# A change to a kernel

A Trainium2 kernel in Tile. Each change is traced through the code before it is run; then its result is given, and at the end why.

## The inputs

From the reference program:

~~~python
D_MODEL = 1024
BATCH = 1
SEQ = 256
DEPTH = 2
GRID_W = 64
CTX_LEN = 256
RWKV_HEADS = 8
RWKV_HEAD_DIM = 64
RWKV_WIDTH = RWKV_HEADS * RWKV_HEAD_DIM
DECAY_LORA = 64
AAA_LORA = 64
GN_EPS = 64e-5
NA_HEADS = 8
NA_HEAD_DIM = 64
NA_WIDTH = NA_HEADS * NA_HEAD_DIM
NA_WIN_R = 8
NA_WIN_C = 16
DIFF_HEADS = 4
DIFF_QK_DIM = 64
DIFF_V_DIM = 2 * DIFF_QK_DIM
DIFF_WIDTH = DIFF_HEADS * DIFF_V_DIM
Q_BLOCK = 128
ROPE_THETA = 10000.0
SUBLN_EPS = 1e-5
N_BRANCH = 3
BRANCH_WIDTH = 512
RMS_EPS = 1e-6
NEG_INF = -1e30
RWKV_SHIFT_WIDTH = 3 * RWKV_WIDTH + 2 * DECAY_LORA + 2 * AAA_LORA
DIFF_QKV_WIDTH = 2 * (DIFF_HEADS * 2 * DIFF_QK_DIM) + DIFF_WIDTH
IN_SIZES = (RWKV_SHIFT_WIDTH, RWKV_WIDTH,
            3 * NA_WIDTH, NA_WIDTH,
            DIFF_QKV_WIDTH, DIFF_WIDTH,
            N_BRANCH * D_MODEL)
D_IN = sum(IN_SIZES)
kernel_name = "hybrid_rwkv7_natten_diffattn_parallel_block"
_drawn_inputs = setup_inputs
def setup_inputs(seed: int = 0) -> dict:
    key = jax.random.key(seed)
    ks = jax.random.split(key, 26)
    f32 = jnp.float32
    D, L = D_MODEL, DEPTH
    nrm = lambda k, shape, s: jax.random.normal(k, shape, f32) * s
    return {
        "x": nrm(ks[0], (BATCH, SEQ, D), 1.0),
        "c": nrm(ks[1], (BATCH, D), 1.0),
        "ctx": nrm(ks[2], (BATCH, CTX_LEN, D), 1.0),
        "c_ctx": nrm(ks[3], (D,), 1.0),
        "w_mod": nrm(ks[4], (L, D, 3 * D), 0.5 * D ** -0.5),
        "b_mod": nrm(ks[5], (L, 3 * D), 0.02),
        "g_pre": 1.0 + nrm(ks[6], (L, D), 0.05),
        "g_post": 1.0 + nrm(ks[7], (L, D), 0.05),
        "w_in": nrm(ks[8], (L, D, D_IN), D ** -0.5),
        "shift_mu": jax.random.uniform(ks[9], (L, 2, RWKV_SHIFT_WIDTH), f32, 0.0, 0.5),
        "k_k": 0.85 + nrm(ks[10], (L, RWKV_WIDTH), 0.05),
        "k_a": 1.0 + nrm(ks[11], (L, RWKV_WIDTH), 0.05),
        "r_k": nrm(ks[12], (L, RWKV_HEADS, RWKV_HEAD_DIM), 0.1),
        "w0": jax.random.uniform(ks[13], (L, 2, RWKV_WIDTH), f32, -6.0, -1.0),
        "w_up": nrm(ks[14], (L, 2, DECAY_LORA, RWKV_WIDTH), 0.1),
        "a0": nrm(ks[15], (L, 2, RWKV_WIDTH), 0.1),
        "a_up": nrm(ks[16], (L, 2, AAA_LORA, RWKV_WIDTH), 0.5 * AAA_LORA ** -0.5),
        "ln_x_g": 1.0 + nrm(ks[17], (L, RWKV_WIDTH), 0.05),
        "ln_x_b": nrm(ks[18], (L, RWKV_WIDTH), 0.02),
        "rpb": nrm(ks[19], (L, NA_HEADS, 2 * NA_WIN_R - 1, 2 * NA_WIN_C - 1), 0.1),
        "lam_q": nrm(ks[20], (L, 2, DIFF_QK_DIM), 0.1),
        "lam_k": nrm(ks[21], (L, 2, DIFF_QK_DIM), 0.1),
        "diff_subln": 1.0 + nrm(ks[22], (L, DIFF_V_DIM), 0.05),
        "w_branch": nrm(ks[23], (L, N_BRANCH, BRANCH_WIDTH, D), BRANCH_WIDTH ** -0.5),
        "w_out": nrm(ks[24], (L, D, D), D ** -0.5),
    }
def setup_inputs(seed=0):
    import zlib
    import numpy as np
    out = dict(_drawn_inputs(seed))
    spreads = {}
    factors = {'g_post': 2.711,
     'a0': 4.408,
     'ln_x_g': 3.565,
     'ln_x_b': 8.0,
     'rpb': 41.576,
     'lam_k': 4.978,
     'diff_subln': 5.38}
    for name, (base, spread) in spreads.items():
        noise = np.random.default_rng([zlib.crc32(name.encode()), seed]).standard_normal(out[name].shape)
        drawn = base * np.exp(spread * noise) if base else spread * noise
        out[name] = __import__('jax').numpy.asarray(drawn.astype(out[name].dtype))
    for name, factor in factors.items():
        out[name] = (out[name] * factor).astype(out[name].dtype)
    return out
~~~

## The kernel

This version passes the check below. Parts that the changes do not touch are left out, as marked.

~~~python
import math
from contextlib import ExitStack
import numpy as np
import concourse.bass as bass
import concourse.tile as tile
from concourse import mybir
from concourse._compat import with_exitstack
F32 = mybir.dt.float32
F32R = mybir.dt.float32r
I32 = mybir.dt.int32
AF = mybir.ActivationFunctionType
ALU = mybir.AluOpType
AX = mybir.AxisListType
PSUM = bass.MemoryType.PSUM
DRAM = bass.MemoryType.DRAM
L = 2
NX = 256
T = 512
# ... lines 19 to 44 left out
    same = p[:, None] // 64 == p[None] // 64
# ... lines 46 to 67 left out
def _layout(x, c, ctx, c_ctx, w_mod, b_mod, g_pre, g_post, w_in, shift_mu, k_k, k_a, r_k,
# ... lines 69 to 95 left out
    out["aup"] = A(a_up).reshape(L, 128, 512)
    ci = np.arange(64)
    cs = np.clip(ci - 8, 0, 48)
    ok = (ci[None] >= cs[:, None]) & (ci[None] < cs[:, None] + 16)
# ... lines 100 to 102 left out
    g = A(rpb)[:, :, dr[:, None, :, None], dc[None, :, None, :]]
    g = np.where(ok[None, None, None, :, None, :], g, np.float32(NEG))
    out["nb"] = g.reshape(L, 4, 2, 2, 128, 256).transpose(0, 3, 1, 4, 2, 5)
    out["cst"] = _constants()
    return {k: np.ascontiguousarray(v, dtype=np.float32) for k, v in out.items()}
NSLOT = 49
class K:
    def __init__(self, tc, io, out, dbg=None):
# ... lines 111 to 116 stand in the diff
    def small(self, w, dt=F32):
        self.n += 1
        return self.smp.tile([128, w], dt, tag=f"s{w}", name=f"s{self.n}")
    def ps(self, tag, shape=(128, 512)):
        self.n += 1
# ... lines 122 to 127 stand in the diff
        return self.nc.vector.tensor_reduce(out=out, in_=in_, axis=AX.X, op=op, **kw)
    def vtr(self, out, in_):
        return self.nc.vector.transpose(out=out, in_=in_)
    def tt(self, out, a, b, op, eng=None):
        return (eng or self.nc.vector).tensor_tensor(out=out, in0=a, in1=b, op=op)
    def ts(self, out, a, s1, s2=None, op0=ALU.mult, op1=None, eng=None):
        kw = dict(op1=op1) if op1 is not None else {}
        return (eng or self.nc.vector).tensor_scalar(out=out, in0=a, scalar1=s1, scalar2=s2, op0=op0, **kw)
    def stt(self, out, a, s, b, op0, op1):
        return self.nc.vector.scalar_tensor_tensor(out=out, in0=a, scalar=s, in1=b, op0=op0, op1=op1)
    def mm(self, out, lhsT, rhs, start=True, stop=True):
        return self.nc.tensor.matmul(out, lhsT=lhsT, rhs=rhs, start=start, stop=stop)
    def tr(self, out, in_):
        k = in_.shape[0]
        return self.nc.tensor.transpose(out, in_, self.ident[0:k, 0:k])
    def copyp(self, out, in_):
        return self.nc.gpsimd.tensor_scalar(out=out, in0=in_, scalar1=1.0, scalar2=None, op0=ALU.mult)
    def rsqrt(self, v, n, scale, eps, op=ALU.add, rows=128):
        a, y, t = self.small(n), self.small(n), self.small(n)
        self.ts(a, v, scale, eps, ALU.mult, op)
        self.ts(y.bitcast(I32), a.bitcast(I32), -0.5, float(0x5F3759DF), ALU.mult, ALU.add)
        self.ts(a, a, -0.5)
        for _ in range(3):
            self.tt(t, y, y, ALU.mult)
            self.tt(t, t, a, ALU.mult)
            self.stt(y, t, 1.5, y, ALU.add, ALU.mult)
        return y
# ... lines 155 to 161 stand in the diff
        h = self.wh.tile([128, 1024], F32R, tag="wh", name=f"wh{self.n}")
        lo = self.wh.tile([128, 1024], F32R, tag="wl", name=f"wl{self.n}")
        self.act(h, w)
        self.tt(lo, w, h.bitcast(F32), ALU.subtract)
        return (h.rearrange("p (a b) -> p a b", a=4), lo.rearrange("p (a b) -> p a b", a=4))
    def split_act(self, src, dhi, dlo, scale=None):
        if scale is None:
            self.act(dhi, src)
            self.tt(dlo, src, dhi.bitcast(F32), ALU.subtract)
        else:
            self.act(dhi, src, scale=scale)
            self.stt(dlo, src, scale, dhi.bitcast(F32), ALU.mult, ALU.subtract)
    def mm3(self, out, lh, rh, start, stop):
        self.mm(out, lh[0], rh[0], start, False)
        self.mm(out, lh[0], rh[1], False, False)
        self.mm(out, lh[1], rh[0], False, stop)
    def z_pair(self, l, c, c0, n):
        wi = self.io["wi"]
        p = [self.ps("z", (128, n)) for _ in range(2)]
        for kh in range(2):
            w = self.split(wi[l, c, kh])
            for j in range(2):
                for k in range(4):
# ... lines 185 to 190 stand in the diff
        p = [self.ps("z", (128, 2, 256)) for _ in range(2)]
        for kh in range(2):
            w = self.split(wi[l, c, kh])
            for t in range(4):
                for k in range(4):
# ... lines 196 to 201 stand in the diff
            else:
                self.cp(dst[t][:, off:off + 256], p[t // 2][:, t % 2, :])
    def params(self, l):
# ... lines 205 to 217 stand in the diff
        self.ts(d[:, 0:14], d[:, 0:14], -1.0, 1.0, ALU.mult, ALU.add)
        P["kkh"] = d[:, 14:18]
        self.ts(P["kkh"], P["kk"], 0.5)
        P["ka2"] = d[:, 18:22]
        self.ts(P["ka2"], P["ka"], 0.5)
        P["ka1"] = d[:, 22:26]
        self.ts(P["ka1"], P["ka"], -0.5, 1.0, ALU.mult, ALU.add)
        P["a0h"] = d[:, 26:34]
        self.ts(P["a0h"], P["a0"], 0.5)
# ... lines 227 to 233 stand in the diff
        e = d[:, 36:38]
        self.red(e, pr, ALU.add)
        self.act(e, e, AF.Exp)
        P["nlam"] = d[:, 38:39]
        self.tt(P["nlam"], d[:, 37:38], d[:, 36:37], ALU.subtract)
        self.ts(P["nlam"], P["nlam"], -li, None, ALU.add)
        return P
    def cvec(self):
# ... lines 242 to 269 stand in the diff
        for s in range(2):
# ... lines 271 to 279 stand in the diff
        for half in range(2):
            p = self.ps("b", (128, 2, 256))
            for j in range(2):
                r = 32 * (2 * half + j) + s
                self.mm(p[:, j, :], self.ident[:, r:r + 1].to_broadcast([128, 128]), P["gt"])
            self.act(G[half], p.rearrange("p a b -> p (a b)"))
        return G
    def pre(self, P, xs):
        hi = [self.slot(dt=F32R) for _ in range(8)]
        lo = [self.slot(dt=F32R) for _ in range(8)]
        ss = self.small(8)
# ... lines 291 to 305 left out
        for k in range(8):
# ... lines 307 to 310 left out
            for s in range(2):
                c = slice(256 * s, 256 * s + 256)
                self.ts(h[:, c], p[:, c], P["A"][:, s, k:k + 1], P["B"][:, s, k:k + 1], ALU.mult, ALU.add)
            self.split_act(h, hi[k], lo[k])
        self.h = (hi, lo)
    def shift(self, P, ps, j, n):
        o = self.slot((128, n))
        self.act(o, ps, AF.Copy, scale=P["mu1"][:, j:j + 1])
        o3, p3 = (a.rearrange("p (s t) -> p s t", t=256) for a in (o, ps))
# ... lines 320 to 354 stand in the diff
                r.append(o)
            lw.append(r)
        ssp = self.ps("b", (128, 2, 4, 2))
        for j in range(2):
            i = 2 * g + j
            sq = self.slot()
            self.act(sq, kS[j], AF.Square, scale=P["kk"][:, i:i + 1])
            for t in range(4):
                self.mm(ssp[:, j, t, :], sq[:, 128 * t:128 * t + 128], self.hsel)
        rn = self.rsqrt(ssp.rearrange("p a b c -> p (a b c)"), 16, 1.0, 1e-24, ALU.max)
        rn = rn.rearrange("p (a b c o) -> p a b c o", a=2, b=4, o=1)
        kkh = []
        for j in range(2):
            i = 2 * g + j
            o = self.slot()
            self.act(o, kS[j], AF.Copy, scale=P["kkh"][:, i:i + 1])
            p = self.ps("b")
            for t in range(4):
                b = self.slot((128, 2, 64))
                self.cp(b, rn[:, j, t].to_broadcast([128, 2, 64]))
# ... lines 375 to 385 stand in the diff
        nc = self.nc
        AR, BK, bv = [], [], []
        base = 256 if sg == 0 else 0
        sl = slice(base, base + 256)
        self.n += 1
        PC = self.par.tile([128, 4, 4], F32, tag="PC", bufs=2, name=f"PC{self.n}")
        for j in range(2):
            i = 2 * g + j
            La = self.ps("b", (128, 2, 256))
            for d in range(2):
                tri = self.trif if d == 0 else self.trib
                for t in range(2):
                    self.mm(La[:, d, 128 * t:128 * t + 128],
                            lw[d][1 - sg][:, t, 128 * j:128 * j + 128], tri)
            Pi = self.pi.tile([128, 2, 4, 65], F32, tag="pi", name=f"pi{self.n}_{j}")
# ... lines 401 to 407 stand in the diff
            for d in range(2):
                for q in range(2):
                    e = Pi[64 * q:64 * q + 64, d, :, 64 * (1 - d)]
                    self.cp(PC[64 * d:64 * d + 64, :, 2 * j + q], e if d == 0 else e[:, ::-1])
            th = self.slot((128, 2, 256))
            for d in range(2):
                p = self.ps("b", (128, 256))
                self.mm(p, P["aup"][64 * d:64 * d + 64, 128 * i:128 * i + 128],
                        la[64 * d:64 * d + 64, sl])
# ... lines 417 to 434 left out
            self.tt(ko, f4(kd), f4(Pv), ALU.mult)
            AR.append(ar)
            BK.append(bk)
            if wy:
                k0 = kd[:, 0, :]
                self.tt(k0, k0, kd[:, 1, :], ALU.add)
                self.stt(k0, rS[j][:, sl], P["rk"][:, i:i + 1], k0, ALU.mult, ALU.mult)
                p = self.ps("b", (128, 256))
                self.mm(p, self.ones, k0)
# ... lines 444 to 449 stand in the diff
        nc = self.nc
        base = 256 if sg == 0 else 0
        W = 128 if wy else 64
        UV = [self.slot((128, 2, 4, 64)) for _ in range(4)]
        p = self.ps("b", (128, 2, 256))
        for t in range(2):
            for j in range(2):
                self.tr(p[:, t, 128 * j:128 * j + 128], vS[j][:, base + 128 * t:base + 128 * t + 128])
# ... lines 458 to 467 left out
        for cp in range(2):
            for d in range(2):
                p = [self.ps("a", (128, 2, 2, W)) for _ in range(2)]
                for cc in range(2):
                    for j in range(2):
                        for q in range(2):
                            r = slice(64 * q, 64 * q + 64)
                            self.mm(p[q][:, cc, j, :], BK[d, j][r, 2 * cp + cc, :], AR[d, j][r, 2 * cp + cc, 0:W])
                m = self.maskf if d == 0 else self.maskb
                m = m[:, 0:W].rearrange("p (o w) -> p o w", o=1).to_broadcast([128, 4, W])
                for q in range(2):
# ... lines 479 to 484 stand in the diff
        for cp in range(2):
            for d in range(2):
# ... lines 487 to 493 left out
        X = self.inv.tile([128, 32, 32], F32, tag="X", bufs=2, name=f"X{self.n}")
        Tm = self.inv.tile([128, 32, 32], F32, tag="Tm", name=f"Tm{self.n}")
        self.vtr(X[0:64], Z[0:64])
# ... lines 497 to 509 stand in the diff
        self.vtr(RB, Tm.rearrange("p a b -> p b a"))
        T64 = self.T64[self.tflip]
# ... lines 512 to 523 left out
        for d in range(2):
            rs, ra = (slice(0, 32), slice(32, 64)) if d == 0 else (slice(96, 128), slice(64, 96))
            cs = slice(32, 64) if d == 0 else slice(0, 32)
            N = RB if d == 0 else RA
            for c in range(4):
                for h in range(4):
                    self.mm(QQ[ra, pack(h, c), :], sc(d, h, c)[rs, cs], N[rs, :, pack(h, c)])
# ... lines 531 to 533 left out
        EE = self.ps("a", (128, 16, 32))
        for d in range(2):
            rs, ra = (slice(0, 32), slice(32, 64)) if d == 0 else (slice(96, 128), slice(64, 96))
            R = RA if d == 0 else RB
            for k in range(16):
# ... lines 539 to 544 stand in the diff
                for cp in range(2):
                    for j in range(2):
                        src = AR[d, j][64 * hp:64 * hp + 64, 2 * cp:2 * cp + 2, 0:64]
# ... lines 548 to 557 left out
        Y = self.slot((128, 2, 4, 64)) if wy else None
# ... lines 559 to 562 left out
        for n in range(4):
# ... lines 564 to 601 left out
                Hn = self.st.tile([128, 4, 64], F32, tag="H", bufs=2, name=f"H{self.n}_{n}")
# ... lines 603 to 612 left out
            if wy:
# ... lines 614 to 618 left out
                for d in range(2):
                    c = cd[d]
                    r = slice(64 * (c % 2), 64 * (c % 2) + 64)
                    if n < 2:
                        if d:
                            self.act(Y[r, c // 2], yp[r])
                        else:
                            self.cp(Y[r, c // 2], yp[r])
# ... lines 627 to 632 stand in the diff
        Y3 = Y.rearrange("p t h i -> p (t h) i")
        mu = self.small(8)
        self.red(mu, Y3, ALU.add)
        self.ts(mu, mu, -1.0 / 64)
        yc = self.slot((128, 8, 64))
        self.tt(yc, Y3, mu.rearrange("p (a o) -> p a o", o=1).to_broadcast([128, 8, 64]), ALU.add)
        sq = self.slot((128, 8, 64))
        self.act(sq, yc, AF.Square)
# ... lines 641 to 645 left out
        base = 256 if sg == 0 else 0
        for j in range(2):
            i = 2 * g + j
            p = self.ps("b", (128, 256))
            for t in range(2):
                self.tr(p[:, 128 * t:128 * t + 128], y4[:, t, 128 * j:128 * j + 128])
            o = self.slot((128, 256))
            gt = self.gate_load(l, 0, i, base, 256)
# ... lines 654 to 691 stand in the diff
        if scale != 1.0:
            self.ts(m, m, scale)
# ... lines 694 to 712 stand in the diff
                    self.act(o, p[j])
# ... lines 714 to 729 stand in the diff
                PT[hp] = [self.slot((128, 2, 256)) for _ in range(2)]
                for qt in range(2):
                    s = self.ps("a")
                    self.mm(s, q[i][r, 128 * qt:128 * qt + 128], k[i][r, :])
                    self.tt(s[:, 0:256], s[:, 0:256], nb[qt][:, hp, :], ALU.add)
                    p, rd = self.softmax(s, 512)
                    self.ts(p, p, rd)
                    pt = self.ps("b", (128, 4, 128))
                    for t in range(4):
# ... lines 739 to 744 stand in the diff
                    PT[hp].append(self.slot((128, 2, 256)))
                    for qt in range(2):
                        s = self.ps("a", (128, 256))
                        self.mm(s, q[i][r, 256 + 128 * qt:384 + 128 * qt], k[i][r, 256:512])
                        p, rd = self.softmax(s, 256)
                        self.ts(p, p, rd)
                        pt = self.ps("b", (128, 2, 128))
# ... lines 752 to 757 stand in the diff
                    self.mm(o[64 * hp:64 * hp + 64, 0:256], v[t][:, 128 * i + 64 * hp:128 * i + 64 * hp + 64],
                            PT[hp][t // 2][:, t % 2], t == 0, t == 3)
            if not last:
                for t in range(2):
                    for hp in range(2):
                        self.mm(o[64 * hp:64 * hp + 64, 256:512],
                                v[2 + t][:, 128 * i + 64 * hp:128 * i + 64 * hp + 64],
                                PT[hp][2][:, t], t == 0, t == 1)
# ... lines 766 to 782 stand in the diff
                    rp = self.ps("b", (128, 256))
                    self.mm(rp, self.rot, o[:, 0:256])
                    t = self.slot((128, 256))
                    self.tt(t, rp, self.sin, ALU.mult)
# ... lines 787 to 796 stand in the diff
            nk, k0 = (4, 0) if qt < 2 else (2, 256)
            op = self.ps("cy"[qt % 2], (128, 4, 128))
            for h in range(4):
                pm = []
                for m in range(2):
                    r = slice(64 * m, 64 * m + 64)
                    s = self.ps("a", (128, 128 * nk))
                    self.mm(s, q[h][r, 128 * qt:128 * qt + 128], k[h][r, k0:512])
# ... lines 805 to 807 left out
                (p0, r0), (p1, _) = pm
                self.ts(p0, p0, r0)
                self.stt(p0, p1, c, p0, ALU.mult, ALU.add)
                pt = self.ps("b", (128, nk, 128))
                for t in range(nk):
                    self.tr(pt[:, t], p0[:, 128 * t:128 * t + 128])
                wt = self.slot((128, nk, 128))
                self.act(wt, pt)
# ... lines 816 to 821 stand in the diff
        ss = self.small(4 * nqt)
# ... lines 823 to 829 stand in the diff
        og = []
        for h in range(4):
            p = self.ps("b", (128, nq))
            for qt in range(nqt):
                self.tr(p[:, 128 * qt:128 * qt + 128], O[qt][:, h])
# ... lines 835 to 850 stand in the diff
                if acc[dt] is None:
                    acc[dt] = self.slot((128, nq))
                    self.stt(acc[dt], th, 1.0, p, ALU.add, ALU.mult)
# ... lines 854 to 859 stand in the diff
            hl = (self.slot((128, nq), F32R), self.slot((128, nq), F32R))
            self.split_act(acc[k], *hl, scale=0.25)
            s.append(hl)
        nt = nq // 128
        y = [[self.slot(), self.slot()] for _ in range(nt)]
        for c in range(4):
            ws = [self.split(self.io["wo"][l, c, kh]) for kh in range(2)]
            p = [self.ps("z", (128, 2, 256)) for _ in range(nt // 2)]
# ... lines 868 to 880 left out
    def residual(self, l, P, y, xsrc, last):
        nt = len(y)
        ss = self.small(2 * nt)
        for t in range(nt):
            for j in range(2):
                junk = self.slot()
                self.act(junk, y[t][j], AF.Square, accum_out=ss[:, 2 * t + j:2 * t + j + 1])
        s4 = self.small(nt)
        self.red(s4, ss.rearrange("p (t j) -> p t j", j=2), ALU.add)
        rs = self.rsqrt(s4, nt, 1.0 / 1024, RMS_EPS)
        xs = []
        for s in range(nt // 2):
            G = self.gate_rows(P, s)
            for t in (2 * s, 2 * s + 1):
# ... lines 895 to 908 stand in the diff
        tc, nc, io = self.tc, self.nc, self.io
        with ExitStack() as es:
            pool = lambda name, bufs, **kw: es.enter_context(tc.tile_pool(name=name, bufs=bufs, **kw))
            self.const = pool("const", 1)
            self.par = pool("par", 1)
            self.slab = pool("slab", NSLOT)
# ... lines 915 to 920 left out
            self.gs, self.gl = pool("gs", 2), pool("gl", 2)
# ... lines 922 to 924 left out
            self.gd = [[dr.tile([128, T], F32, tag=f"gd{l}_{i}", name=f"gd{l}_{i}") for i in range(12)] for l in range(L)]
            self.md = [[dr.tile([128, T], F32, tag=f"md{l}_{i}", name=f"md{l}_{i}") for i in range(24)] for l in range(L)]
# ... lines 927 to 970 stand in the diff
    arrays = _layout(**inputs)
    nc = _bacc.Bacc("TRN2", target_bir_lowering=False, num_devices=1)
    io = {k: nc.dram_tensor(f"in_{k}", v.shape, F32, kind="ExternalInput").ap() for k, v in arrays.items()}
    out = nc.dram_tensor("out_x", (NX, 1024), F32, kind="ExternalOutput").ap()
    with tile.TileContext(nc) as tc:
        K(tc, io, out).run()
    r = _run(nc, [{f"in_{k}": v for k, v in arrays.items()}], core_ids=[0])
    return r.results[0]["out_x"].reshape(1, NX, 1024)
~~~

## The check

Each version is built for the chip and then run in the instruction-level simulator with its race detector on. The run must end, and the outputs must be finite and agree with the reference within bounds. A version can fail by a data race, a semaphore race, a deadlock, NaN or inf, wrong values, a read of memory that it has not written, or a refusal by the build. The simulator fills memory that was never written with NaN and refuses most reads of bytes that still belong to an earlier tile. Tile gives a tile its slot at its first write; tiles of one tag take their slots in the order in which the code first writes them, while other ready work may be reordered; a deadlock over slots is found when the kernel is built.

## Change 1, to the kernel above

~~~diff
--- before.py
+++ after.py
@@ -111,6 +111,9 @@
         self.tc, self.nc, self.io, self.out = tc, tc.nc, io, out
         self.dbg = dbg or {}
         self.n = 0
+        self.have = {}
+        self.yl = (8, 4, 20, 5, 5, 2.5, 2, 4, 3)
+        self.prio = None
     def slot(self, shape=(128, 512), dt=F32):
         self.n += 1
         return self.slab.tile(list(shape), dt, tag="k", name=f"k{self.n}")
@@ -122,6 +125,12 @@
         return self.psp.tile(list(shape), F32, tag=tag, bufs=self.psb.get(tag, 2), name=f"{tag}{self.n}")
     def act(self, out, in_, func=AF.Copy, **kw):
         return self.nc.scalar.activation(out=out, in_=in_, func=func, **kw)
+    def dma(self, eng, out, in_):
+        return eng.dma_start(out=out, in_=in_)
+    def mset(self, eng, ap, v):
+        return eng.memset(ap, v)
+    def rcp(self, out, in_):
+        return self.nc.vector.reciprocal(out=out, in_=in_)
     def cp(self, out, in_):
         return self.nc.vector.tensor_copy(out, in_)
     def red(self, out, in_, op, **kw):
@@ -155,7 +164,7 @@
     def chunk(self, ap):
         self.n += 1
         w = self.wr.tile([128, 1024], F32, tag="wr", name=f"wr{self.n}")
-        self.nc.sync.dma_start(out=w, in_=ap.rearrange("p a b -> p (a b)"))
+        self.dma(self.nc.sync, w, ap.rearrange("p a b -> p (a b)"))
         return w
     def split(self, ap):
         w = self.chunk(ap)
@@ -185,6 +194,8 @@
                     kk = 4 * kh + k
                     self.mm3(p[j], [a[:, k, 128 * j:128 * j + 128] for a in w],
                              [h[kk][:, c0:c0 + n] for h in self.h], kk == 0, kk == 7)
+            if kh == 0:
+                yield n * 0.0102
         return p
     def z_tok(self, l, c, dst, off):
         wi = self.io["wi"]
@@ -196,6 +207,8 @@
                     kk = 4 * kh + k
                     self.mm3(p[t // 2][:, t % 2, :], [h[kk][:, 128 * t:128 * t + 128] for h in self.h],
                              [a[:, k, :] for a in w], kk == 0 and t % 2 == 0, kk == 7 and t % 2 == 1)
+            if kh == 0:
+                yield 5.2
         for t in range(4):
             if t % 2:
                 self.act(dst[t][:, off:off + 256], p[t // 2][:, t % 2, :])
@@ -205,13 +218,9 @@
         nc, io = self.nc, self.io
         P = {}
         pc = self.par.tile([128, NPC], F32, tag="pc", bufs=2, name=f"pc{l}")
-        nc.gpsimd.dma_start(out=pc, in_=io["pc"][l])
+        self.dma(nc.gpsimd, pc, io["pc"][l])
         for k, (a, b) in PCOL.items():
             P[k] = pc[:, a:b]
-        for nm, shp in (("wup", [65, 2, 512]), ("aup", [128, 512]), ("lam", [128, 256])):
-            t = self.par.tile(shp, F32, tag=nm, name=f"{nm}{l}")
-            nc.gpsimd.dma_start(out=t, in_=io[nm][l])
-            P[nm] = t
         d = self.par.tile([128, 64], F32, tag="dv", bufs=2, name=f"dv{l}")
         P["mu1"] = d[:, 0:14]
         self.tt(d[:, 0:14], P["mup"], P["mun"], ALU.add)
@@ -227,7 +236,8 @@
         li = 0.8 - 0.6 * math.exp(-0.3 * l)
         P["sub"] = d[:, 34:35]
         self.ts(P["sub"], P["subln"], 1.0 - li)
-        lam = P["lam"]
+        lam = self.slot((128, 256))
+        self.dma(nc.gpsimd, lam, io["lam"][l])
         pr = self.slot((128, 2, 64))
         self.tt(pr, lam[:, 0:128].rearrange("p (a b) -> p a b", a=2),
                 lam[:, 128:256].rearrange("p (a b) -> p a b", a=2), ALU.mult)
@@ -242,28 +252,28 @@
         c = self.const.tile([128, 8, 2], F32, tag="cv", name="cv")
         th = self.const.tile([128, 8, 2], F32, tag="cvt", name="cvt")
         self.cs = self.const.tile([128, 8, 16, 2], F32, tag="cs", name="cs")
-        self.nc.gpsimd.dma_start(out=c, in_=self.io["cv"])
+        self.dma(self.nc.gpsimd, c, self.io["cv"])
         self.act(th, c, AF.Tanh, scale=0.5)
         self.stt(th, th, 1.0, c, ALU.add, ALU.mult)
         self.ts(self.cs, th.rearrange("p k (o s) -> p k o s", o=1).to_broadcast([128, 8, 16, 2]), 0.5)
-    def mod(self, l, P):
-        io = self.io
-        rows = [self.slot(), self.slot()]
-        for i in range(2):
-            self.nc.gpsimd.dma_start(out=rows[i], in_=io["rows"][l, :, 512 * i:512 * i + 512])
-        mp1, mp2 = self.ps("b", (128, 2, 256)), self.ps("b", (128, 256))
-        for part in range(3):
-            for k in range(8):
-                w = self.chunk(io["wm"][l, part, k])
-                for g in range(4):
-                    o = mp1[32 * g:32 * g + 32, part, :] if part < 2 else mp2[32 * g:32 * g + 32, :]
-                    self.mm(o, self.cs[:, k].rearrange("p a b -> p (a b)"), w[:, 256 * g:256 * g + 256],
-                            k == 0, k == 7)
-        r1 = self.slot()
-        self.tt(r1, mp1.rearrange("p a b -> p (a b)"), rows[0], ALU.add)
-        tq = self.ps("b", (128, 4, 4, 32))
+    def mod_part(self, l, part, out):
+        for k in range(8):
+            w = self.chunk(self.io["wm"][l, part, k])
+            for g in range(4):
+                self.mm(out[32 * g:32 * g + 32, :], self.cs[:, k].rearrange("p a b -> p (a b)"),
+                        w[:, 256 * g:256 * g + 256], k == 0, k == 7)
+            if k % 4 == 3:
+                yield 2.0
+    def mod_rows(self, l, P):
+        row = self.slot()
+        self.dma(self.nc.gpsimd, row, self.io["rows"][l, :, 0:512])
+        mp = self.ps("z", (128, 2, 256))
+        for part in range(2):
+            yield from self.mod_part(l, part, mp[:, part, :])
+        self.tt(row, mp.rearrange("p a b -> p (a b)"), row, ALU.add)
+        tq = self.ps("z", (128, 4, 4, 32))
         for q in range(4):
-            self.tr(tq[:, q].rearrange("p a b -> p (a b)"), r1[:, 128 * q:128 * q + 128])
+            self.tr(tq[:, q].rearrange("p a b -> p (a b)"), row[:, 128 * q:128 * q + 128])
         A = self.par.tile([128, 2, 4, 2], F32, tag="mA", bufs=2, name=f"mA{l}")
         B = self.par.tile([128, 2, 4, 2], F32, tag="mB", bufs=2, name=f"mB{l}")
         gp = P["gpre"].rearrange("p (g q) -> p g q", q=2)
@@ -271,9 +281,14 @@
             self.stt(A[:, s], tq[:, 2:4, :, s].rearrange("p q g -> p g q"), 1.0, gp, ALU.add, ALU.mult)
             self.cp(B[:, s], tq[:, 0:2, :, s].rearrange("p q g -> p g q"))
         P["A"], P["B"] = A.rearrange("p s g q -> p s (g q)"), B.rearrange("p s g q -> p s (g q)")
+    def mod_gate(self, l, P):
+        row = self.slot()
+        self.dma(self.nc.gpsimd, row, self.io["rows"][l, :, 512:1024])
+        mp = self.ps("z", (128, 256))
+        yield from self.mod_part(l, 2, mp)
         gt = self.par.tile([128, 256], F32, tag="gt", bufs=2, name=f"gt{l}")
-        self.tt(gt, mp2, rows[1][:, 0:256], ALU.add)
-        self.tt(gt, gt, rows[1][:, 256:512], ALU.mult)
+        self.tt(gt, mp, row[:, 0:256], ALU.add)
+        self.tt(gt, gt, row[:, 256:512], ALU.mult)
         P["gt"] = gt
     def gate_rows(self, P, s):
         G = [self.slot(), self.slot()]
@@ -320,35 +335,42 @@
         self.stt(o3[:, :, 1:], p3[:, :, :-1], P["mup"][:, j:j + 1], o3[:, :, 1:], ALU.mult, ALU.add)
         self.stt(o3[:, :, :-1], p3[:, :, 1:], P["mun"][:, j:j + 1], o3[:, :, :-1], ALU.mult, ALU.add)
         return o
+    def rwkv_z(self, l, P, g, nq):
+        r = []
+        for c, n in ((2 + g, T), (g, nq), (4 + g, T)):
+            p = yield from self.z_pair(l, c, 0, n)
+            r.append([self.shift(P, p[j], 2 * c + j, n) for j in range(2)])
+            yield n * 0.0102
+        self.have["rz", l, g] = r
     def rwkv(self, l, P, last):
         nq = NX if last else T
-        pw, pa = self.z_pair(l, 6, 0, T)
+        pw, pa = self.now(self.z_pair(l, 6, 0, T))
         wl = self.shift(P, pw, 12, T)
         la = self.shift(P, pa, 13, T)
         tw = []
         for d in range(2):
             t = self.slot((65, 512))
             self.act(t[0:64], wl[64 * d:64 * d + 64], AF.Tanh)
-            self.nc.gpsimd.memset(t[64:65], 1.0)
+            self.mset(self.nc.gpsimd, t[64:65], 1.0)
             tw.append(t)
+        P["aup"] = self.slot()
+        self.dma(self.nc.gpsimd, P["aup"], self.io["aup"][l])
+        self.now(self.rwkv_z(l, P, 0, nq))
         for g in range(2):
-            self.rwkv_group(l, P, g, nq, last, tw, la)
+            yield from self.rwkv_group(l, P, g, nq, last, tw, la)
     def rwkv_group(self, l, P, g, nq, last, tw, la):
         nc = self.nc
-        pk = self.z_pair(l, 2 + g, 0, T)
-        kS = [self.shift(P, pk[j], 4 + 2 * g + j, T) for j in range(2)]
-        pr = self.z_pair(l, g, 0, nq)
-        rS = [self.shift(P, pr[j], 2 * g + j, nq) for j in range(2)]
-        pv = self.z_pair(l, 4 + g, 0, T)
-        vS = [self.shift(P, pv[j], 8 + 2 * g + j, T) for j in range(2)]
+        kS, rS, vS = self.need("rz", l, g)
         lw = []
+        wup = self.slot((65, 2, 256))
+        self.dma(nc.gpsimd, wup, self.io["wup"][l, :, :, 256 * g:256 * g + 256])
         for d in range(2):
             r = []
             for hf in range(2):
                 p = self.ps("b", (128, 2, 256))
                 for t in range(2):
                     tt = 2 * hf + t
-                    self.mm(p[:, t, :], tw[d][:, 128 * tt:128 * tt + 128], P["wup"][:, d, 256 * g:256 * g + 256])
+                    self.mm(p[:, t, :], tw[d][:, 128 * tt:128 * tt + 128], wup[:, d, :])
                 o = self.slot((128, 2, 256))
                 self.act(o, p, AF.Tanh, scale=0.5)
                 self.ts(o, o, 1.0, None, ALU.add)
@@ -375,11 +397,12 @@
                 self.tr(p[:, 128 * t:128 * t + 128], b.rearrange("p a b -> p (a b)"))
             self.tt(o, o, p, ALU.mult)
             kkh.append(o)
+        yield 10
         H = None
         for sg in range(2):
             wy = sg == 1 or not last
-            AR, BK, PC, bv = self.rwkv_prep(P, g, sg, wy, kS, rS, vS, kkh, lw, la)
-            H, Y = self.rwkv_seg(l, g, sg, wy, AR, BK, vS, PC, H)
+            AR, BK, PC, bv = yield from self.rwkv_prep(P, g, sg, wy, kS, rS, vS, kkh, lw, la)
+            H, Y = yield from self.rwkv_seg(l, g, sg, wy, AR, BK, vS, PC, H)
             if wy:
                 self.readout(l, P, g, sg, Y, bv)
     def rwkv_prep(self, P, g, sg, wy, kS, rS, vS, kkh, lw, la):
@@ -401,7 +424,7 @@
             Pv = self.slot((128, 2, 256))
             inc = bass.AP(Pi.tensor, Pi.offset + 1, [list(Pi.ap[0]), [259, 2], [65, 4], [1, 64]])
             for d in range(2):
-                nc.gpsimd.memset(Pi[:, d, :, 64 * d:64 * d + 1], 1.0)
+                self.mset(nc.gpsimd, Pi[:, d, :, 64 * d:64 * d + 1], 1.0)
             La4 = La.rearrange("p d (c t) -> p d c t", t=64)
             self.act(inc, La4, AF.Exp)
             self.act(Pv, La, AF.Exp, scale=-1.0)
@@ -444,6 +467,7 @@
                 o = self.slot((128, 256))
                 self.tt(o, vS[j][:, sl], p, ALU.mult)
                 bv.append(o)
+            yield self.yl[0]
         return ({(d, j): AR[j][:, d] for d in range(2) for j in range(2)},
                 {(d, j): BK[j][:, d] for d in range(2) for j in range(2)}, PC, bv)
     def rwkv_seg(self, l, g, sg, wy, AR, BK, vS, PC, H):
@@ -479,6 +503,7 @@
                     s = self.slot((128, 2, 2, W))
                     self.tt(s.rearrange("p c j w -> p (c j) w"), p[q].rearrange("p c j w -> p (c j) w"), m, ALU.mult)
                     S[d, q, cp] = s
+            yield self.yl[1]
         sc = lambda d, h, c: S[d, h % 2, c // 2][:, c % 2, h // 2, :]
         pack = lambda h, c: 8 * (h % 2) + 2 * c + h // 2
         Z = self.Zb
@@ -497,13 +522,14 @@
         self.vtr(X[64:128].rearrange("p a b -> p b a"), Z[64:128])
         nc.gpsimd.affine_select(out=Tm, in_=X, pattern=[[1, 32], [-1, 32]], compare_op=ALU.is_gt,
                                 fill=0.0, base=0, channel_multiplier=0)
-        nc.gpsimd.memset(Tm.rearrange("p a b -> p (a b)")[:, 0:1024:33], 1.0)
+        self.mset(nc.gpsimd, Tm.rearrange("p a b -> p (a b)")[:, 0:1024:33], 1.0)
         for s in range(1, 31):
             m = 31 - s
             tmp = self.inv.tile([128, m, s], F32, tag="tmp", bufs=2, name=f"tmp{self.n}_{s}")
             self.tt(tmp, X[:, s + 1:, s:s + 1].to_broadcast([128, m, s]),
                     Tm[:, s:s + 1, 0:s].to_broadcast([128, m, s]), ALU.mult)
             self.tt(Tm[:, s + 1:, 0:s], Tm[:, s + 1:, 0:s], tmp, ALU.add)
+        yield self.yl[2]
         RA = self.inv.tile([128, 32, 32], F32, tag="X", bufs=2, name=f"RA{self.n}")
         RB = self.inv.tile([128, 32, 32], F32, tag="X", bufs=2, name=f"RB{self.n}")
         self.vtr(RA, Tm)
@@ -539,6 +565,7 @@
                 self.mm(EE[rs, k, :], Qs[ra, k, :], R[ra, :, k])
         self.act(T64[0:32, :, 32:64], EE[0:32])
         self.cp(T64[96:128, :, 0:32], EE[96:128])
+        yield self.yl[3]
         for d in range(2):
             r = slice(64 * d, 64 * d + 64)
             for hp in range(2):
@@ -627,6 +654,7 @@
                     else:
                         self.tt(Y[r, c // 2], yp[r], Y[r, c // 2], ALU.add)
             H = Hn
+            yield self.yl[4]
         return H, Y
     def readout(self, l, P, g, sg, Y, bv):
         nc = self.nc
@@ -654,38 +682,41 @@
             self.act(o, p, AF.Identity, scale=P["lng"][:, i:i + 1], bias=P["lnb"][:, i:i + 1])
             self.tt(o, o, bv[j], ALU.add)
             self.tt(o, o, gt, ALU.mult)
-            nc.gpsimd.dma_start(out=self.od[l][i][:, base:base + 256], in_=o)
+            self.dma(nc.gpsimd, self.od[l][i][:, base:base + 256], o)
     def rwkv_out(self, l, nq):
         og = []
         for i in range(4):
             o = self.slot((128, nq))
-            self.nc.gpsimd.dma_start(out=o, in_=self.od[l][i][:, :nq])
-            og.append((self.slot((128, nq), F32R), self.slot((128, nq), F32R)))
-            self.split_act(o, *og[-1])
+            self.dma(self.nc.gpsimd, o, self.od[l][i][:, :nq])
+            og.append(o)
         return og
     def gate_load(self, l, b, i, c0, n):
+        self.need("gate", l, 4 * b + i)
         t = self.gl.tile([128, n], F32, tag="gl", name=f"gl{self.n}_{b}{i}{c0}")
         self.n += 1
-        self.nc.gpsimd.dma_start(out=t, in_=self.gd[l][4 * b + i][:, c0:c0 + n])
+        self.dma(self.nc.gpsimd, t, self.gd[l][4 * b + i][:, c0:c0 + n])
         return t
-    def gates(self, l, n, which):
-        c0s = (7, 15, 23)
-        for b in which:
-            if b < 3:
-                for jj in range(2):
-                    p = self.z_pair(l, c0s[b] + jj, 0, n)
-                    for j in range(2):
-                        th = self.gs.tile([128, n], F32, tag="gs", name=f"gs{self.n}_{j}")
-                        self.act(th, p[j], AF.Tanh, scale=0.5)
-                        self.stt(th, th, 1.0, p[j], ALU.add, ALU.mult)
-                        self.nc.gpsimd.dma_start(out=self.gd[l][4 * b + 2 * jj + j][:, :n], in_=th)
-            else:
-                for jj in range(4):
-                    p = self.z_pair(l, 25 + 4 * (b - 3) + jj, 0, n)
-                    for j in range(2):
-                        th = self.gs.tile([128, n], F32, tag="gs", name=f"gs{self.n}_{j}")
-                        self.act(th, p[j], AF.Tanh, scale=0.5)
-                        self.nc.gpsimd.dma_start(out=self.md[l][8 * (b - 3) + 2 * jj + j][:, :n], in_=th)
+    def gates(self, l, n, b):
+        for jj in range(2):
+            p = yield from self.z_pair(l, (7, 15, 23)[b] + jj, 0, n)
+            for j in range(2):
+                th = self.gs.tile([128, n], F32, tag="gs", name=f"gs{self.n}_{j}")
+                self.act(th, p[j], AF.Tanh, scale=0.5)
+                self.stt(th, th, 1.0, p[j], ALU.add, ALU.mult)
+                i = 4 * b + 2 * jj + j
+                self.dma(self.nc.gpsimd, self.gd[l][i][:, :n], th)
+                self.have["gate", l, i] = True
+            yield n * 0.0102
+    def mgates(self, l, n, b):
+        for jj in range(4):
+            p = yield from self.z_pair(l, 25 + 4 * b + jj, 0, n)
+            for j in range(2):
+                th = self.gs.tile([128, n], F32, tag="gs", name=f"gs{self.n}_{j}")
+                self.act(th, p[j], AF.Tanh, scale=0.5)
+                i = 8 * b + 2 * jj + j
+                self.dma(self.nc.gpsimd, self.md[l][i][:, :n], th)
+                self.have["mgate", l, i] = True
+            yield n * 0.0102
     def softmax(self, s, nk, scale=1.0):
         m = self.small(1)
         self.red(m, s, ALU.max, negate=True)
@@ -694,19 +725,18 @@
         p, den = self.slot((128, nk)), self.small(1)
         self.act(p, s, AF.Exp, scale=scale, bias=m, accum_out=den)
         rd = self.small(1)
-        self.nc.vector.reciprocal(out=rd, in_=den)
+        self.rcp(rd, den)
         return p, rd
-    def na(self, l, last):
-        nc = self.nc
-        nq = NX if last else T
+    def na_z(self, l, nq):
         q, k = [], []
         for jj in range(2):
-            p = self.z_pair(l, 9 + jj, 0, nq)
+            p = yield from self.z_pair(l, 9 + jj, 0, nq)
             for j in range(2):
                 o = self.slot((128, nq))
                 self.act(o, p[j], scale=0.125)
                 q.append(o)
-            p = self.z_pair(l, 11 + jj, 0, T)
+            yield nq * 0.0102
+            p = yield from self.z_pair(l, 11 + jj, 0, T)
             for j in range(2):
                 o = self.slot()
                 if j:
@@ -714,16 +744,23 @@
                 else:
                     self.cp(o, p[j])
                 k.append(o)
+            yield 5.2
         v = [self.slot() for _ in range(4)]
         for jj in range(2):
-            self.z_tok(l, 13 + jj, v, 256 * jj)
+            yield from self.z_tok(l, 13 + jj, v, 256 * jj)
+            yield 5.2
+        self.have["na", l] = q, k, v
+    def na(self, l, last):
+        nc = self.nc
+        nq = NX if last else T
+        q, k, v = self.need("na", l)
         og = []
         for i in range(4):
             PT = {}
             nb = []
             for qt in range(2):
                 b = self.slot((128, 2, 256))
-                nc.gpsimd.dma_start(out=b, in_=self.io["nb"][l, qt, i])
+                self.dma(nc.gpsimd, b, self.io["nb"][l, qt, i])
                 nb.append(b)
             for hp in range(2):
                 r = slice(64 * hp, 64 * hp + 64)
@@ -739,6 +776,7 @@
                         self.tr(pt[:, t], p[:, 128 * t:128 * t + 128])
                     for hf in range(2):
                         self.act(PT[hp][hf][:, :, 128 * qt:128 * qt + 128], pt[:, 2 * hf:2 * hf + 2])
+                    yield self.yl[5]
             if not last:
                 for hp in range(2):
                     r = slice(64 * hp, 64 * hp + 64)
@@ -752,6 +790,7 @@
                         for t in range(2):
                             self.tr(pt[:, t], p[:, 128 * t:128 * t + 128])
                         self.act(PT[hp][2][:, :, 128 * qt:128 * qt + 128], pt)
+                        yield self.yl[6]
             o = self.ps("cy"[i % 2], (128, nq))
             for t in range(4):
                 for hp in range(2):
@@ -766,17 +805,14 @@
             gt = self.gate_load(l, 1, i, 0, nq)
             of = self.slot((128, nq))
             self.tt(of, o, gt, ALU.mult)
-            og.append((self.slot((128, nq), F32R), self.slot((128, nq), F32R)))
-            self.split_act(of, *og[-1])
-        return og
-    def diff(self, l, P, last):
-        nc = self.nc
-        nq = NX if last else T
+            og.append(of)
+        self.have["og", l, 1] = og
+    def diff_z(self, l, nq):
         qk = [[], []]
         for w in range(2):
             n = nq if w == 0 else T
             for jj in range(2):
-                p = self.z_pair(l, 17 + 2 * w + jj, 0, n)
+                p = yield from self.z_pair(l, 17 + 2 * w + jj, 0, n)
                 for j in range(2):
                     o = self.slot((128, n))
                     self.act(o, p[j])
@@ -787,10 +823,17 @@
                     self.tt(o[:, 0:256], o[:, 0:256], self.cos, ALU.mult)
                     self.tt(o[:, 0:256], o[:, 0:256], t, ALU.add)
                     qk[w].append(o)
+                yield n * 0.0102
         q, k = qk
         v = [self.slot() for _ in range(4)]
         for jj in range(2):
-            self.z_tok(l, 21 + jj, v, 256 * jj)
+            yield from self.z_tok(l, 21 + jj, v, 256 * jj)
+            yield 5.2
+        self.have["diff", l] = q, k, v
+    def diff(self, l, P, last):
+        nc = self.nc
+        nq = NX if last else T
+        q, k, v = self.need("diff", l)
         nqt = 2 if last else 4
         O = []
         for qt in range(nqt):
@@ -816,6 +859,7 @@
                 for t in range(nk):
                     self.mm(op[:, h, :], wt[:, t], v[t + k0 // 128][:, 128 * h:128 * h + 128],
                             t == 0, t == nk - 1)
+                yield self.yl[7] if qt < 2 else self.yl[8]
             o = self.slot((128, 4, 128))
             self.act(o, op)
             O.append(o)
@@ -823,7 +867,7 @@
         for qt in range(nqt):
             sq = self.slot((128, 4, 128))
             self.act(sq, O[qt], AF.Square)
-            nc.vector.tensor_reduce(out=ss[:, 4 * qt:4 * qt + 4], in_=sq, axis=AX.X, op=ALU.add)
+            self.red(ss[:, 4 * qt:4 * qt + 4], sq, ALU.add)
         rs = self.rsqrt(ss, 4 * nqt, 1.0 / 128, SUBLN_EPS).rearrange("p (a b o) -> p a b o", b=4, o=1)
         for qt in range(nqt):
             self.tt(O[qt], O[qt], rs[:, qt].to_broadcast([128, 4, 128]), ALU.mult)
@@ -835,16 +879,20 @@
             gt = self.gate_load(l, 2, h, 0, nq)
             of = self.slot((128, nq))
             self.stt(of, p, P["sub"], gt, ALU.mult, ALU.mult)
+            og.append(of)
+        self.have["og", l, 2] = og
+    def merge(self, l, b, acc, nq):
+        og = []
+        for o in self.rwkv_out(l, nq) if b == 0 else self.need("og", l, b):
             og.append((self.slot((128, nq), F32R), self.slot((128, nq), F32R)))
-            self.split_act(of, *og[-1])
-        return og
-    def merge(self, l, b, og, acc, nq):
+            self.split_act(o, *og[-1])
         for c in range(4):
             w = self.split(self.io["wb"][l, b, c])
             for j in range(2):
                 dt = 2 * c + j
+                self.need("mgate", l, 8 * b + dt)
                 th = self.gl.tile([128, nq], F32, tag="gl", name=f"ml{self.n}_{dt}")
-                self.nc.gpsimd.dma_start(out=th, in_=self.md[l][8 * b + dt][:, :nq])
+                self.dma(self.nc.gpsimd, th, self.md[l][8 * b + dt][:, :nq])
                 p = self.ps("z", (128, nq))
                 for k in range(4):
                     self.mm3(p, [a[:, k, 128 * j:128 * j + 128] for a in w], og[k], k == 0, k == 3)
@@ -854,6 +902,7 @@
                 else:
                     self.stt(th, th, 1.0, p, ALU.add, ALU.mult)
                     self.tt(acc[dt], acc[dt], th, ALU.add, self.nc.gpsimd)
+            yield nq * 0.0102
     def outproj(self, l, acc, nq):
         s = []
         for k in range(8):
@@ -895,14 +944,14 @@
                 r = []
                 for j in range(2):
                     xo = self.slot()
-                    self.nc.sync.dma_start(out=xo, in_=xsrc[128 * t:128 * t + 128, 512 * j:512 * j + 512])
+                    self.dma(self.nc.sync, xo, xsrc[128 * t:128 * t + 128, 512 * j:512 * j + 512])
                     self.stt(y[t][j], y[t][j], rs[:, t:t + 1], G[j], ALU.mult, ALU.mult)
                     self.tt(xo, xo, y[t][j], ALU.add)
                     r.append(xo)
                     if last:
-                        self.nc.sync.dma_start(out=self.out[128 * t:128 * t + 128, 512 * j:512 * j + 512], in_=xo)
+                        self.dma(self.nc.sync, self.out[128 * t:128 * t + 128, 512 * j:512 * j + 512], xo)
                     elif t < 2:
-                        self.nc.gpsimd.dma_start(out=self.xd[128 * t:128 * t + 128, 512 * j:512 * j + 512], in_=xo)
+                        self.dma(self.nc.gpsimd, self.xd[128 * t:128 * t + 128, 512 * j:512 * j + 512], xo)
                 xs.append(r)
         return xs
     def run(self):
@@ -927,44 +976,86 @@
             self.od = [[dr.tile([128, T], F32, tag=f"od{l}_{i}", name=f"od{l}_{i}") for i in range(4)] for l in range(L)]
             self.xd = dr.tile([NX, 1024], F32, tag="xd", name="xd")
             cst = self.const.tile([128, NCC], F32, tag="cst", name="cst")
-            nc.gpsimd.dma_start(out=cst, in_=io["cst"])
+            self.dma(nc.gpsimd, cst, io["cst"])
             for k, (a, b) in CCOL.items():
                 setattr(self, k, cst[:, a:b])
             self.Zb = self.const.tile([128, 32, 32], F32, tag="Zb", name="Zb")
-            nc.gpsimd.memset(self.Zb, 0.0)
+            self.mset(nc.gpsimd, self.Zb, 0.0)
             self.T64 = [self.const.tile([128, 16, 64], F32, tag=f"T64{i}", name=f"T64{i}") for i in range(2)]
             for t in self.T64:
-                nc.gpsimd.memset(t, 0.0)
+                self.mset(nc.gpsimd, t, 0.0)
             self.tflip = 0
             xs = []
             for t in range(4):
                 r = []
                 for j in range(2):
                     o = self.slot()
-                    nc.scalar.dma_start(out=o, in_=io["xt"][128 * t:128 * t + 128, 512 * j:512 * j + 512])
+                    self.dma(nc.scalar, o, io["xt"][128 * t:128 * t + 128, 512 * j:512 * j + 512])
                     r.append(o)
                 xs.append(r)
             self.cvec()
             P = self.params(0)
-            self.mod(0, P)
+            self.now(self.mod_rows(0, P))
             for l in range(L):
                 last = l == L - 1
                 nq = NX if last else T
                 self.pre(P, xs)
-                self.gates(l, nq, [0])
-                self.rwkv(l, P, last)
-                self.gates(l, nq, range(1, 6))
                 acc = [None] * 8
-                og = self.na(l, last)
-                self.merge(l, 0, self.rwkv_out(l, nq), acc, nq)
-                self.merge(l, 1, og, acc, nq)
-                og = self.diff(l, P, last)
-                self.merge(l, 2, og, acc, nq)
+                def fill1():
+                    if l == 0:
+                        yield from self.mod_gate(l, P)
+                    yield from self.gates(l, nq, 0)
+                    yield from self.gates(l, nq, 1)
+                    yield from self.rwkv_z(l, P, 1, nq)
+                    yield from self.gates(l, nq, 2)
+                    for b in range(3):
+                        yield from self.mgates(l, nq, b)
+                    yield from self.na_z(l, nq)
+                self.weave(self.rwkv(l, P, last), fill1())
+                self.weave(self.na(l, last), self.chain(self.merge(l, 0, acc, nq), self.diff_z(l, nq)))
+                nxt = []
+                if not last:
+                    PN = self.params(l + 1)
+                    nxt = [self.mod_rows(l + 1, PN), self.mod_gate(l + 1, PN)]
+                self.weave(self.diff(l, P, last), self.chain(self.merge(l, 1, acc, nq), *nxt))
+                self.now(self.merge(l, 2, acc, nq))
                 y = self.outproj(l, acc, nq)
                 xs = self.residual(l, P, y, io["xt"] if l == 0 else self.xd, last)
                 if not last:
-                    P = self.params(l + 1)
-                    self.mod(l + 1, P)
+                    P = PN
+    def chain(self, *gens):
+        for g in gens:
+            yield from g
+    def now(self, gen):
+        try:
+            while True:
+                next(gen)
+        except StopIteration as e:
+            return e.value
+    def need(self, *key):
+        while key not in self.have:
+            next(self.fill)
+        return self.have[key]
+    def weave(self, main, fill):
+        self.fill = fill
+        debt = 0.0
+        while True:
+            try:
+                if self.prio:
+                    with self.tc.high_priority(self.prio):
+                        w = next(main)
+                else:
+                    w = next(main)
+            except StopIteration:
+                break
+            debt += w
+            while debt > 0:
+                try:
+                    debt -= next(fill)
+                except StopIteration:
+                    break
+        for _ in fill:
+            pass
 def kernel(**inputs):
     import concourse.bacc as _bacc
     from concourse.bass_utils import run_bass_kernel_spmd as _run
~~~

### Trace

1. Hunks in diff order.
 - `__init__`: adds `have`, `yl`, `prio`. Wrappers `dma`, `mset`, `rcp` keep the same engines and operands.
 - `z_pair`, `z_tok`: become generators that hold two "z" PSUM tiles over a yield.
 - `params`: `wup`, `aup`, `lam` leave `par`. `lam` takes a slab tile (tag "k", 49 slots).
 - `mod`: split into `mod_rows` and `mod_gate`, on tag "z".
 - `rwkv_z`, `na_z`, `diff_z`: produce slab tiles early and store them in `have`.
 - `rwkv`, `rwkv_prep`, `rwkv_seg`, `na`, `diff`, `merge`: yield weights. `aup` and `wup` are slab tiles.
 - `gates`, `mgates`: mark DRAM tiles as written. `merge` now does the split.
 - `run`: `weave` interleaves main and fill by debt. `NSLOT = 49` is unchanged.

2. Names. `gate_load` asks for `("gate", l, 4*b+i)`, and `gates` stores the same tuple after its DMA. `mgates` stores `8*b + 2*jj + j`, which `merge` reads as `8*b + dt`. Could `need` inside a running fill call `next` on itself? `merge` 0 runs after `weave` drained fill1 (`for _ in fill: pass`), and `merge` 1 runs after `na` stored its `og`. Every key exists by then, so no re-entry.

3. `mod_rows`. The columns 0:512 of `rows` match the old `rows[0]`, and 512:1024 match `rows[1]`. Part 1's `k == 0` start clears the bank's bits in its quadrant, but part 0 has finished accumulating; the Trainium skill's PSUM page says only bits are cleared, not data. The values stand. `P["gt"]` is written by fill1 before `residual` in layer 0, and by the diff weave for layer 1.

4. "z" tiles over a yield. Printed main code takes "z" only before the fill starts or after it is drained. The sizes in `psb` are left out. Nothing printed in `rwkv_seg`, `na` or `diff` asks for "z".

5. Parameters of two layers overlap during layer 0's diff: `pc`, `dv`, `mA`, `mB`, `gt` each have `bufs=2`, and at most two generations are live. That fits. `wup[:, d, :]` is the same 256-column slice as before.

6. Slab slots, layer 0, group 0, sg 0. Is the pool exceeded? Live in the seg, of the `self.slot` calls printed: hi and lo 16, la 1, tw 2, aup 1, the z tiles of group 0 6, `lw[d][0]` 2, kkh 2, bv 2, UV 4, S 8, Y 1 = 45. Fill costs: `mod_gate` 4, two `gates` 41.8, then `rwkv_z` reaches 56.2, 66.6, 77.1. Main is at 54 after `yl[2]`, at 64 after n = 0, at 69 after n = 1. So two group-1 tiles are added by 54, and four by 64: 49. The last two come at main 74, after the S tiles of the chunks done at n = 0 and 1 are released. That is on the limit, with unseen lines in between; no failure follows from the print.

7. Layer 0 `na` weave. Main advances 18 per i (four of 2.5, four of 2). At main 16, fill writes `acc[6]`: h 16, q/k/v 12, PT 6, og 8, acc 7 = 49. At main 68, the first `z_tok` of `diff_z` writes four v tiles: h 16, na v 4, `q[3]` and `k[3]` 2, acc 8, og 3, PT 5, diff q/k 8, v 4 = 50. Does that deadlock? The matmuls into `o[..., 0:256]` read only `PT[hp][0]`, `PT[hp][1]` and v, all written, and need no new slab tile. They may be reordered ahead and release six slots. This place can be scheduled.

8. Layer 1 has `nq` = 256, so the fill is cheaper while the main weights stay the same. Fill: `gates` 0 and 1 take 20.9; `rwkv_z` 10.44 + 5.22 + 10.44 reaches 47.0; `gates` 2 reaches 57.4; `mgates` 3 × 4 × 5.22 reaches 120.1; `na_z` q/k pairs 31.3 reach 151.4; two `z_tok` 20.8 reach 172.2. Main: each group is 10 + 2 × (16 + 8 + 20 + 5 + 20) = 148. Group 1 begins at 148, yields 10 (158), and its sg 0 prep ends at 174. The prep yield stands outside `if wy`, so it counts here too. Hence all 12 tiles of `na_z` are written before group 1's first `rwkv_seg`: the v tiles get their first write in the step run at main 158.

9. Live slab tiles in that seg (group 1, sg 0, last layer):
 - hi and lo: 16, still read by `diff_z` in the next weave.
 - la 1 and aup 1, read by sg 1's prep.
 - kS 2, rS 2, vS 2, read by sg 1.
 - `lw[d][0]` 2, kkh 2, read by sg 1's prep.
 - na q 4, k 4, v 4 = 12, read by `na` after the weave.
 - `UV = [self.slot(...) for _ in range(4)]`: 4.
 - `s = self.slot((128, 2, 2, W))` over cp, d, q: 8. W = 64 still takes a whole slot.
 - bv and Y: 0, as `wy` is false.
 The sum is 16 + 2 + 6 + 4 + 12 + 4 + 8 = 52, against 49.

10. Can reordering release three? The S tiles are read by the chunk loop, which rests on the 32×32 inverses built from all heads and chunks, so S tiles that exist wait for those that do not. Should UV get its first write only in the loop, 48 are taken without it and its four still do not fit. The `na` tiles need the softmax tile `p`, a later first write of tag "k". The h tiles go only after `diff_z`'s own "k" tiles. For `lw[d][0]`, sg 1's first `La` matmuls could run ahead, but j = 1's `La` follows "b" tiles whose readers write `Pv` and `th`, both later "k" tiles. Even two slots from there would leave 50. kS, rS, kkh, la and aup are likewise read by work that writes later "k" tiles; vS is also read into them. Nothing ahead frees a third slot.

11. Was this in the earlier order? There, `na`'s z work came after `rwkv` ended, so the 12 tiles were absent: about 39 live. The change alone adds them.

12. Weighing. Names, values, DRAM order and parameter buffers hold. Layer 0 sits at the limit but can be scheduled. Layer 1, group 1, sg 0 needs at least 52 slots of 49, with every holder waiting on work that itself needs a later slot of the same tag. The forecast is a slot deadlock found when the kernel is built, before any value is computed. The remaining doubt lies in the left-out lines of `rwkv_seg`.

Verdict before the run: it deadlocks (chance of passing: 13 in 100).

### Result

The version deadlocked.

~~~text
DeadlockException: Deadlock detected!
Tile ml1876_0_13548 (needed by I-13549, InstDMACopy from kernel.py::129) is waiting for a slot of tag 'gl' of pool 'gl' (bufs=2); all of that tag's slots are held by gl1849_020_13478, gl1852_030_13488.
Tile wh1900_13662 (needed by I-13664, InstActivation from kernel.py::127) is waiting for a slot of tag 'wh' of pool 'wh' (bufs=2); all of that tag's slots are held by wh1876_13544, wh1887_13602.
Tile wr1938_13845 (needed by I-13846, InstDMACopy from kernel.py::129) is waiting for a slot of tag 'wr' of pool 'wr' (bufs=3); all of that tag's slots are held by wr1900_13660, wr1911_13718, wr1931_13797.
Tile b1779_12865 (needed by I-12866, InstMatmult from kernel.py::148) is waiting for a slot of tag 'b' of pool 'psp' (bufs=2); all of that tag's slots are held by b1775_12846, b1778_12862.
Tile k1745_12450 (needed by I-12451, InstTensorTensor from kernel.py::141) is waiting for a slot of tag 'k' of pool 'slab' (bufs=49); all of that tag's slots are held by k1318_8614, k1319_8615, k1320_8616, k1321_8617, k1322_8618, k1323_8619, k1324_8620, k1325_8621, k1326_8622, k1327_8623, k1328_8624, k1329_8625, k1330_8626, k1331_8627, k1332_8628, k1333_8629, k1376_8826, k1379_8836, k1471_9586, k1472_9590, k1485_9684, k1486_9688, k1492_9866, k1493_9870, k1616_11423, k1617_11425, k1633_11655, k1634_11657, k1651_11847, k1652_11849, k1662_11961, k1663_11963, k1679_12015, k1683_12027, k1692_12064, [cut]
Tile a1747_12453 (needed by I-12455, InstMatmult from kernel.py::148) is waiting for a slot of tag 'a' of pool 'psp' (bufs=2); all of that tag's slots are held by a1743_12439, a1746_12452.
If the tiles on a line above must be live at the same time, raise bufs= for their tag or give some of them another tag.
  line 1066, in kernel: with tile.TileContext(nc) as tc:
~~~

## Trying a fix

Steps 8 to 10 found it: k1745, an S tile of layer 1's group 1, sg 0, waits for tag 'k', all 49 slots held. The printed holders, cut short, include the 16 h tiles k1318 to k1333. a1747 and b1779 wait downstream.

~~~diff
--- before.py
+++ after.py
@@ -106,5 +106,5 @@
     out["cst"] = _constants()
     return {k: np.ascontiguousarray(v, dtype=np.float32) for k, v in out.items()}
-NSLOT = 49
+NSLOT = 52
 class K:
     def __init__(self, tc, io, out, dbg=None):
@@ -1011,6 +1011,9 @@
                     for b in range(3):
                         yield from self.mgates(l, nq, b)
-                    yield from self.na_z(l, nq)
+                    if not last:
+                        yield from self.na_z(l, nq)
                 self.weave(self.rwkv(l, P, last), fill1())
+                if last:
+                    self.now(self.na_z(l, nq))
                 self.weave(self.na(l, last), self.chain(self.merge(l, 0, acc, nq), self.diff_z(l, nq)))
                 nxt = []
~~~

Holding `na_z` back in the last layer takes 12 tiles out of the stuck segment: 52 become 40. Its later `na` weave reaches about 49, so three more slots give room; their 6144 bytes per partition fit in the 7168 that wup, aup and lam left in `par`. Layer 0 had been scheduled, with its order unchanged. The risks are a later slot cycle in the merges and wrong values, neither yet exercised. Chance of passing: 83 in 100.

The patched version passed the check.

The run confirms that the two hunks together pass the check; the patched version was not run on a chip. They cure the slot shortage: demand falls and the pool grows. By step 9's count the `na_z` hunk alone would cover that segment, but neither hunk was run alone. Given up is the last layer's overlap of `na_z` with `rwkv`. The "about 49" for the later weave is given without a count, and the run does not measure it.

## Why change 1 failed

The rule comes from the check's description: a slot is granted at first write, in code order. A pool is therefore too small once tiles whose release waits on a later first write of the same tag hold every slot. Here, by step 10, all eight S tiles must live until the chunk loop; the message shows the sixth of them waiting with 49 slots held.

Before the change two things kept the count at about 39: `na` made its z tiles only after `rwkv` had ended, and `aup` stood in `par`.

On a chip. The build stops while the instructions are being ordered, so no program exists and nothing reaches a chip.

The trace in hindsight. The forecast was right. Step 9 decided it, with step 8 timing the v tiles at main 158; recounted, fill already stands at 151.4 after main 148, and it passes 156.6 and reaches 161.8 there. Steps 7, 8 and 11 recount correctly.

The failing run bears on step 7: the stuck tiles belong to layer 1, so layer 0's count of 50 could likely be scheduled, and so could step 6's limit of 49. Steps 6 and 10 leaned on left-out lines of `rwkv_seg`; step 4 left the sizes in `psb` unseen. The message does not print the last 14 holders, so the second kkh tile, the four v, the four UV and the five S tiles are inferred from the count. The patched version passed with both a lower demand and 52 slots, so its run does not measure the exact need.

To carry over. When work of a later phase is woven into an earlier one on a shared pool, count the live tiles at the tightest point of each layer, with the weave's yield weights run by hand, and compare with `bufs`. A layer with cheaper filler can pull the later tiles in sooner than the layer with larger shapes.
